# A change to a kernel

A Trainium2 kernel in raw Bass. Each change is traced through the code before it is run; then its result is given, and at the end why.

## The inputs

From the reference program:

~~~python
D_MODEL = 1024
BATCH = 1
SEQ = 256
DEPTH = 2
HEAD_DIM = 64
MOBA_HEADS = 8
DSA_HEADS = 8
MOBA_BLOCK = 256
MOBA_TOPK = 3
MOBA_QCHUNK = 32
DSA_TOPK = 256
DSA_QBLOCK = 128
IDX_HEADS = 4
IDX_DIM = 64
REL_BUCKETS = 32
REL_MAX_DIST = 1024
MLA_HEADS = 16
MLA_Q_RANK = 384
MLA_KV_RANK = 256
MLA_NOPE = 64
MLA_ROPE = 32
MLA_V = 64
MLA_QK = MLA_NOPE + MLA_ROPE
MLA_QBLOCK = 128
ROPE_BASE = 10000.0
D_FF_DENSE = 2816
N_EXPERTS = 8
TOP_K = 2
D_FF_EXPERT = 3584
EPS = 1e-6
EVEN_IN_SIZES = [MOBA_HEADS * HEAD_DIM] * 3 + [DSA_HEADS * HEAD_DIM] * 3 + [IDX_HEADS * IDX_DIM, IDX_DIM, IDX_HEADS]
D_IN_EVEN = sum(EVEN_IN_SIZES)
ODD_IN_SIZES = [MLA_Q_RANK, MLA_KV_RANK, MLA_ROPE]
D_IN_ODD = sum(ODD_IN_SIZES)
kernel_name = "hybrid_moba_dsa_mla_moe"
_drawn_inputs = setup_inputs
def setup_inputs(seed: int = 0) -> dict:
    key = jax.random.key(seed)
    ks = iter(jax.random.split(key, 40))
    f32 = jnp.float32
    def w(shape, fan_in):
        return jax.random.normal(next(ks), shape, f32) * (fan_in ** -0.5)
    def gain(shape):
        return 1.0 + 0.1 * jax.random.normal(next(ks), shape, f32)
    NE = (DEPTH + 1) // 2
    NO = DEPTH // 2
    return {
        "x": jax.random.normal(next(ks), (BATCH, SEQ, D_MODEL), f32),
        "rel_bias": 0.5 * jax.random.normal(next(ks), (REL_BUCKETS, MOBA_HEADS + DSA_HEADS), f32),
        "mix_norm_e": gain((NE, D_MODEL)),
        "w_in_e": w((NE, D_MODEL, D_IN_EVEN), D_MODEL),
        "moba_q_norm": gain((NE, HEAD_DIM)),
        "moba_k_norm": gain((NE, HEAD_DIM)),
        "dsa_q_norm": gain((NE, HEAD_DIM)),
        "dsa_k_norm": gain((NE, HEAD_DIM)),
        "w_out_e": w((NE, (MOBA_HEADS + DSA_HEADS) * HEAD_DIM, D_MODEL), (MOBA_HEADS + DSA_HEADS) * HEAD_DIM),
        "ffn_norm_e": gain((NE, D_MODEL)),
        "w_gate_e": w((NE, D_MODEL, D_FF_DENSE), D_MODEL),
        "w_up_e": w((NE, D_MODEL, D_FF_DENSE), D_MODEL),
        "w_down_e": w((NE, D_FF_DENSE, D_MODEL), D_FF_DENSE),
        "mix_norm_o": gain((NO, D_MODEL)),
        "w_in_o": w((NO, D_MODEL, D_IN_ODD), D_MODEL),
        "q_a_norm": gain((NO, MLA_Q_RANK)),
        "kv_a_norm": gain((NO, MLA_KV_RANK)),
        "w_uq": w((NO, MLA_Q_RANK, MLA_HEADS * MLA_QK), MLA_Q_RANK),
        "w_ukv": w((NO, MLA_KV_RANK, MLA_HEADS * (MLA_NOPE + MLA_V)), MLA_KV_RANK),
        "mla_q_norm": gain((NO, MLA_QK)),
        "mla_k_norm": gain((NO, MLA_QK)),
        "w_out_o": w((NO, MLA_HEADS * MLA_V, D_MODEL), MLA_HEADS * MLA_V),
        "ffn_norm_o": gain((NO, D_MODEL)),
        "w_router": w((NO, D_MODEL, N_EXPERTS), D_MODEL),
        "b_router": 0.01 * jax.random.normal(next(ks), (NO, N_EXPERTS), f32),
        "w_gate_o": w((NO, N_EXPERTS, D_MODEL, D_FF_EXPERT), D_MODEL),
        "w_up_o": w((NO, N_EXPERTS, D_MODEL, D_FF_EXPERT), D_MODEL),
        "w_down_o": w((NO, N_EXPERTS, D_FF_EXPERT, D_MODEL), D_FF_EXPERT),
    }
def setup_inputs(seed=0):
    import zlib
    import numpy as np
    out = dict(_drawn_inputs(seed))
    spreads = {}
    factors = {}
    for name, (base, spread) in spreads.items():
        noise = np.random.default_rng([zlib.crc32(name.encode()), seed]).standard_normal(out[name].shape)
        drawn = base * np.exp(spread * noise) if base else spread * noise
        out[name] = __import__('jax').numpy.asarray(drawn.astype(out[name].dtype))
    for name, factor in factors.items():
        out[name] = (out[name] * factor).astype(out[name].dtype)
    return out
~~~

## The kernel

This version passes the check below. Parts that the changes do not touch are left out, as marked.

~~~python
import concourse.bass as bass
from concourse import mybir
from contextlib import ExitStack
P = 128
S = 256
TT = S // P
D = 1024
DC = D // P
HD = 64
NH = 16
IDXH = 4
BUCKETS = 32
# ... lines 13 to 32 left out
NT = 512
# ... lines 34 to 48 left out
def hybrid_trunk(nc, x, rel_bias, mix_norm_e, w_in_e, moba_q_norm, moba_k_norm, dsa_q_norm,
# ... lines 50 to 57 left out
    def plan(aps):
        first = len(chunks)
        chunks.extend(aps)
        return first
# ... lines 62 to 64 left out
    C_OUTE = plan([rows(w_out_e, kh * 512, 4, n * NT, NT) for kh in range(2) for n in range(2)])
# ... lines 66 to 76 left out
    with ExitStack() as ctx:
        sems = {}
        def sem(name):
            if name not in sems:
                sems[name] = ctx.enter_context(nc.semaphore(name))
            return sems[name]
# ... lines 83 to 89 left out
        a_hi = sb("a_hi", [P, DC, S], f32r)
        a_lo = sb("a_lo", [P, DC, S], f32r)
# ... lines 92 to 132 left out
        mix_hi, z2 = place(z1, "mix_hi", [P, DC // 2, S], f32r)
        mix_lo, _ = place(z2, "mix_lo", [P, DC // 2, S], f32r)
# ... lines 135 to 175 left out
        PS = ctx.enter_context(nc.psum_tensor("PS", [P, 8, NT], f32))
        bias_dram = nc.dram_tensor("bias_scratch", [16, LOG], f32)
        raw_full = [sem(f"raw_full{i}") for i in range(RAW)]
        hi_done, lo_done, mm_done = sem("hi_done"), sem("lo_done"), sem("mm_done")
# ... lines 180 to 219 left out
        def _(sp):
# ... lines 221 to 257 left out
            def pair_weights(p, k0, large_e, small_e):
                for k in range(k0, PAIR_CHUNKS):
# ... lines 260 to 286 left out
        def _(act):
# ... lines 288 to 299 left out
            def norm_evac(q, half):
                for c in (2 * half, 2 * half + 1):
                    act.wait_ge(sem("norm_t"), 4 * q + c + 1)
                    for d in range(2):
                        dc = 2 * c + d
                        nc.scalar.activation(a_hi[:, dc, :], PS[:, 4 + c, d * S:(d + 1) * S], ACT.Copy,
# ... lines 306 to 320 left out
            def pair_step(s):
                if s >= 3:
                    p = s - 3
                    act.wait_ge(sem("at_pv"), 2 * p + 2)
                    nc.scalar.activation(mix_hi[:, p, :] if p < 4 else a_hi[:, p, :], PS[:, 7, 0:S], ACT.Copy)\
                        .then_inc(sem("at_ohi"), 1)
                if 2 <= s < NH // 2 + 2:
                    for h in (2 * s - 4, 2 * s - 3):
                        act.wait_ge(sem("at_tr"), h + 1)
                        if h >= 2:
                            act.wait_ge(sem("at_pv"), h - 1)
                        nc.scalar.activation(pT[:, h % 2, :], PS[:, 6, 0:LOG], ACT.Copy).then_inc(sem("at_pt"), 1)
# ... lines 333 to 339 left out
            def heads(h0, n, logits, probs_t):
                for s in range(n + 4):
# ... lines 342 to 355 left out
                    if s >= 4 and (h0 + s - 4) % 2:
                        h = h0 + s - 4
                        act.wait_ge(sem("at_pv"), h + 1)
                        nc.scalar.activation(a_hi[:, h // 2 % 8, :], PS[:, h // 2 % 2, 0:S], ACT.Copy)\
# ... lines 360 to 377 left out
            def qk_evac(m):
                for half in range(2):
                    act.wait_ge(sem("qk_tr"), 2 * m + half + 1)
                    bank = turn_bank(m, half)
                    src = PS[:, bank, :].rearrange("p (d t) -> p d t", d=2)
                    if m == 0:
                        if half == 0:
                            ins = nc.scalar.activation(iqT[:, :, :], src, ACT.Copy)
                        else:
                            ins = nc.scalar.activation(ikT[:, :], PS[:, bank, 0:S], ACT.Copy)
# ... lines 388 to 431 left out
            pair_step(2)
# ... lines 433 to 436 left out
            pair_step(3)
            root(5)
            pair_exp(3)
            split_to(C_OUTE + 1)
            qk_evac(4)
            pair_step(4)
            pair_exp(4)
            split_to(C_OUTE + 2)
            for s in (5, 6):
                pair_step(s)
                pair_exp(s)
            split_to(C_OUTE + 3)
            pair_step(7)
            pair_exp(7)
            split_to(C_OUTE + 4)
            for s in (8, 9, 10):
                pair_step(s)
# ... lines 454 to 491 left out
            def lat_evac(ds):
                for d in ds:
                    bank, off = ((4, 0), (4, S), (5, 0), (6, 0), (6, S))[d]
                    act.wait_ge(sem("lat_tr"), bank - 3)
                    nc.scalar.activation(lat_hi[:, d, :], PS[:, bank, off:off + S], ACT.Copy,
# ... lines 497 to 547 left out
            heads(NH, NH, lg1, pT1)
# ... lines 549 to 559 left out
            def gathered(n):
                for h in range(2):
                    act.wait_ge(sem("moe_gath"), 2 * n + h + 1)
                    nc.scalar.activation(a_hi[:, 4 * h:4 * h + 4, 0:P],
                                         PS[:, 4 + h, :].rearrange("p (d t) -> p d t", d=4), ACT.Copy)\
                        .then_inc(sem("moe_xhi"), 1)
            def gathered_small(p):
                act.wait_ge(sem("sm_gath"), p + 1)
                nc.scalar.activation(a_hi[:, :, P:P + HALF], PS[:, 5, :].rearrange("p (d t) -> p d t", d=DC), ACT.Copy)\
                    .then_inc(sem("sm_xhi"), 1)
            def result(i, done, bank, weight, dst=y_hi):
                act.wait_ge(mm_done, C_MOE + done + i * EXPERT_CHUNKS)
                nc.scalar.activation(dst[:, :].rearrange("p (a n) -> p a n", a=2), PS[:, bank:bank + 2, :], ACT.Copy,
# ... lines 573 to 688 left out
        def _(dve):
# ... lines 690 to 722 left out
            def norm_split(q, half):
                for c in (2 * half, 2 * half + 1):
                    dve.wait_ge(sem("norm_hi"), 8 * q + 2 * c + 2)
                    for d in range(2):
                        dc = 2 * c + d
                        nc.vector.scalar_tensor_tensor(out=a_lo[:, dc, :], in0=PS[:, 4 + c, d * S:(d + 1) * S],
                                                       scalar=gain[:, 8 * q + dc:8 * q + dc + 1],
                                                       in1=a_hi[:, dc, :].bitcast(f32), op0=ALU.mult,
# ... lines 731 to 747 left out
            def pair_logits(s):
                for h in (2 * s, 2 * s + 1):
# ... lines 750 to 752 left out
                    bank = PS[:, 4 + h % 2, :]
                    for t, (a, b) in enumerate(((0, P), (P, LOG))):
                        out, top = lg[:, h % 4, a:b], nm[:, h, 2 + t:3 + t]
                        if h >= 8:
                            ins = nc.vector.tensor_tensor(out, bank[:, a:b], brev[:, h, 0:b - a][:, ::-1], ALU.add)
                        else:
                            ins = nc.vector.tensor_tensor_reduce(out, bank[:, a:b], brev[:, h, 0:b - a][:, ::-1],
# ... lines 760 to 775 left out
            def pair_low(p):
                dve.wait_ge(sem("at_ohi"), p + 1)
                high, low = (mix_hi, mix_lo) if p < 4 else (a_hi, a_lo)
                nc.vector.tensor_tensor(low[:, p, :], PS[:, 7, 0:S], high[:, p, :], ALU.subtract).then_inc(sem("at_olo"), 1)
            def heads(h0, n, logits, bias):
                for s in range(n + 5):
                    if s < n:
# ... lines 783 to 786 left out
                        bank = PS[:, 4 + h % 2, :]
                        for t, (a, b) in enumerate(((0, P), (P, LOG))):
                            out, top = logits[:, h % 4, a:b], nm[:, h, 2 + t:3 + t]
                            if bias and h >= 8:
                                ins = nc.vector.tensor_tensor(out, bank[:, a:b], brev[:, h, 0:b - a][:, ::-1], ALU.add)
                            else:
                                ins = nc.vector.tensor_tensor_reduce(
                                    out, bank[:, a:b], brev[:, h, 0:b - a][:, ::-1] if bias else mask[:, a:b],
# ... lines 795 to 810 left out
                    if s >= 5 and (h0 + s - 5) % 2:
                        h = h0 + s - 5
                        dve.wait_ge(sem("at_ohi"), h // 2 + 1)
                        nc.vector.tensor_tensor(a_lo[:, h // 2 % 8, :], PS[:, h // 2 % 2, 0:S], a_hi[:, h // 2 % 8, :],
                                                ALU.subtract).then_inc(sem("at_olo"), 1)
# ... lines 816 to 833 left out
            def index_tile():
# ... lines 835 to 837 left out
                nc.vector.tensor_tensor(idxn[:, :, 320:384], pair[:, :, 256:320], token_scale(0, [P, TT, HD]), ALU.mult)
                nc.vector.scalar_tensor_tensor(out=st[:, 16:24].rearrange("p (t h) -> p t h", t=TT), in0=pair[:, :, 320:324],
                                               scalar=HD ** -0.5 * IDXH ** -0.5, in1=token_scale(0, [P, TT, IDXH]),
                                               op0=ALU.mult, op1=ALU.mult).then_inc(sem("tile_read"), 1)
                dve.wait_ge(sem("brow_mm"), 1)
                nc.vector.tensor_copy(brow[:, :], PS[0:16, 7, 0:LOG]).then_inc(sem("brow_set"), 1)
            def value_tile(n):
                dve.wait_ge(mm_done, C_IN + 2 * n + 2)
                nc.vector.tensor_tensor(v0[:, :, (n // 6) * NT:(n // 6 + 1) * NT], pair_of(n), token_scale(0, [P, TT, NT]),
                                        ALU.mult).then_inc(sem("tile_read"), 1)
            def mean_squares(n):
                m = IN_TURN[n]
                dve.wait_ge(sem("sq_set"), m)
                nc.vector.tensor_reduce(st[:, 80:96], sq[:, :, :].rearrange("p t (h d) -> p (t h) d", d=HD), AX.X, ALU.add)\
                    .then_inc(sem("sq_read"), 1)
                dve.wait_ge(sem("sq_read"), m)
                nc.vector.scalar_tensor_tensor(out=st[:, 48:64].rearrange("p (t h) -> p t h", t=TT),
                                               in0=st[:, 80:96].rearrange("p (t h) -> p t h", t=TT), scalar=1.0 / HD,
                                               in1=nst[:, 0, 13:15].unsqueeze(2).to_broadcast([P, TT, 8]),
                                               op0=ALU.mult, op1=ALU.add).then_inc(sem("qk_ms"), 1)
            def normal_tile(n):
                m = IN_TURN[n]
                dve.wait_ge(sem("qk_rt"), m)
                step(nc.vector.reciprocal(st[:, 48:64], st[:, 64:80]))
                if m >= 3:
                    dve.wait_ge(sem("qk_tr"), 2 * (m - 1))
                nc.vector.tensor_tensor(qn[:, m % 2, :, :].rearrange("p t (h d) -> p t h d", d=HD),
                                        pair_of(n).rearrange("p t (h d) -> p t h d", d=HD),
                                        st[:, 48:64].rearrange("p (t h) -> p t h", t=TT).unsqueeze(3).to_broadcast([P, TT, 8, HD]),
                                        ALU.mult).then_inc(sem("tile_read"), 1)
            def index_score(h):
                dve.wait_ge(sem("idx_relu"), h + 1)
                for t, (a, b) in enumerate(((0, P), (P, LOG))):
                    if h:
                        dve.wait_ge(sem("idx_acc"), 2 * h - 1 + t)
                    nc.vector.scalar_tensor_tensor(out=score[:, a:b], in0=relu[:, h % 2, a:b],
                                                   scalar=st[:, 16 + 4 * t + h:17 + 4 * t + h],
                                                   in1=(score[:, a:b] if h else cst[:, K_MASK + a:K_MASK + b]),
                                                   op0=ALU.mult, op1=ALU.add).then_inc(sem("idx_acc"), 1)
            split_to(C_IN + 4)
            index_tile()
            split_to(C_IN + 6)
            mean_squares(1)
            normal_tile(1)
            split_to(C_IN + 7)
            dve.wait_ge(sem("cst_in"), 16)
            index_score(0)
            index_score(1)
            split_to(C_IN + 8)
            mean_squares(2)
            index_score(2)
            index_score(3)
            dve.wait_ge(sem("idx_acc"), 2 * IDXH)
            normal_tile(2)
            split_to(C_IN + 9)
            top_rounds(0, 2)
            split_to(C_IN + 10)
            top_rounds(2, 4)
            value_tile(3)
            split_to(C_IN + 11)
            top_rounds(4, 5)
            dve.wait_ge(sem("bias_in"), 16)
            pair_logits(0)
            split_to(C_IN + 12)
            top_rounds(5, 6)
            pair_logits(1)
            mean_squares(4)
            pair_norm(0)
            normal_tile(4)
            split_to(C_IN + 13)
            pair_logits(2)
            pair_norm(1)
# ... lines 910 to 940 stand in the diff
                nc.vector.tensor_tensor(half, half, result, ALU.add).then_inc(sem("resid"), 1)
            def residuals(q, c_out):
                split_to(c_out + 3)
                dve.wait_ge(mm_done, c_out + 2 + (q == 1))
                residual(0, PS[:, 0:2, :])
                split_to(c_out + 5)
                norm_split(q, 0)
                if q == 1:
                    split_to(c_out + 6)
                dve.wait_ge(mm_done, c_out + 4)
                residual(1, PS[:, 2:4, :])
                norm_split(q, 1)
                norm_scale(q)
            residuals(1, C_OUTE)
            def ff_evac(j):
                for k in range(FB0[j], FB0[j + 1]):
                    dve.wait_ge(sem("ff_hi"), k + 1)
                    nc.vector.tensor_tensor(act_lo[:, 2 * k:2 * k + 2, :],
                                            PS[:, 4 + k % 4, :].rearrange("p (d t) -> p d t", d=2),
                                            act_hi[:, 2 * k:2 * k + 2, :], ALU.subtract).then_inc(sem("ff_lo"), 1)
            for k in range(4 * FF_TILES + 4):
                split_to(max(nsplit[0], C_FF + k + 1))
                if k % 4 == 1 and k >= 5:
                    j = (k - 5) // 4
                    w = FF_W[j]
                    dve.wait_ge(sem("gate_read"), j + 1)
                    dve.wait_ge(mm_done, C_FF + 4 * j + 4)
                    if j >= 2:
                        dve.wait_ge(sem("ff_tr"), FB0[j - 1])
                    for t in range(TT):
                        ins = nc.vector.scalar_tensor_tensor(out=hn[:, j % 2, t, 0:w], in0=PS[:, 2 + t, 0:w],
                                                             scalar=nst[:, 1, 10 + t:11 + t], in1=sg[:, t, 0:w],
                                                             op0=ALU.mult, op1=ALU.mult)
                    ins.then_inc(sem("up_read"), 1)
                if k % 4 == 3 and k >= 7:
                    ff_evac((k - 7) // 4)
            split_to(C_LAT + 1)
            dve.wait_ge(sem("down_half"), 1)
            residual(0, PS[:, 0:2, :])
            split_to(C_LAT + 2)
            dve.wait_ge(mm_done, C_LAT)
            residual(1, PS[:, 2:4, :])
            norm_split(2, 0)
            split_to(C_LAT + 3)
            norm_split(2, 1)
            norm_scale(2)
            split_to(C_LAT + 4)
            def lat_split(ds):
                for d in ds:
                    bank, off = ((4, 0), (4, S), (5, 0), (6, 0), (6, S))[d]
                    dve.wait_ge(sem("lat_hi"), (2, 2, 3, 5, 5)[d])
                    nc.vector.scalar_tensor_tensor(out=lat_lo[:, d, :], in0=PS[:, bank, off:off + S],
                                                   scalar=gain[:, G_QA + d:G_QA + d + 1],
                                                   in1=lat_hi[:, d, :].bitcast(f32), op0=ALU.mult, op1=ALU.subtract)\
                        .then_inc(sem("lat_lo"), 1)
            dve.wait_ge(sem("lat_ss"), 2)
            nc.vector.scalar_tensor_tensor(out=st[:, 30:32], in0=st[:, 24:26], scalar=1.0 / QR, in1=nst[:, 2, 13:15],
                                           op0=ALU.mult, op1=ALU.add).then_inc(sem("lat_ms"), 1)
            dve.wait_ge(sem("lat_rt"), 1)
            step(nc.vector.reciprocal(st[:, 44:46], st[:, 34:36]))
            for t in range(TT):
                ins = nc.vector.tensor_scalar(latn[:, t, 0:QR], PS[:, t, 0:QR], st[:, 44 + t:45 + t], None, ALU.mult)
            ins.then_inc(sem("lat_n"), 1)
            split_to(C_HEADS + 2)
            lat_split((0, 1, 2))
            dve.wait_ge(sem("lat_ss"), 6)
            nc.vector.scalar_tensor_tensor(out=st[:, 32:34], in0=st[:, 26:28], scalar=1.0 / KVR, in1=nst[:, 2, 13:15],
                                           op0=ALU.mult, op1=ALU.add).then_inc(sem("lat_ms"), 1)
            dve.wait_ge(sem("lat_rt"), 2)
            step(nc.vector.reciprocal(st[:, 46:48], st[:, 36:38]))
            for t in range(TT):
                nc.vector.tensor_scalar(kpe[:, t, :], PS[:, 2 + t, KVR:KVR + ROPE], nst[:, 2, 10 + t:11 + t], None, ALU.mult)
# ... lines 1013 to 1074 left out
            heads(NH, NH, lg1, False)
# ... lines 1076 to 1187 left out
            def gathered(n):
                for h in range(2):
                    dve.wait_ge(sem("moe_xhi"), 2 * n + h + 1)
                    nc.vector.tensor_tensor(a_lo[:, 4 * h:4 * h + 4, 0:P], PS[:, 4 + h, :].rearrange("p (d t) -> p d t", d=4),
                                            a_hi[:, 4 * h:4 * h + 4, 0:P], ALU.subtract).then_inc(sem("moe_xlo"), 1)
            def gathered_small(p):
                dve.wait_ge(sem("sm_xhi"), p + 1)
                nc.vector.tensor_tensor(a_hi[:, :, P + HALF:2 * P], PS[:, 5, :].rearrange("p (d t) -> p d t", d=DC),
                                        a_hi[:, :, P:P + HALF], ALU.subtract).then_inc(sem("sm_xlo"), 1)
            def last_esplit(k):
                c = C_MOE + k
                i = 2 * (PAIRS - 1)
                for half in range(2):
# ... lines 1201 to 1205 left out
                    part = lambda w: w.rearrange("p (k n) -> p k n", k=2)[:, :, cols]
                    nc.vector.tensor_tensor(part(w_lo[:, c % RAW, :]), part(raw[:, c % RAW, :]), part(w_hi[:, c % STG, :]),
# ... lines 1208 to 1222 left out
            def result(i, bank, weight, hi=y_hi, lo=y_lo):
                dve.wait_ge(sem("moe_yhi"), i + 1)
                nc.vector.scalar_tensor_tensor(out=lo[:, :].rearrange("p (a n) -> p a n", a=2), in0=PS[:, bank:bank + 2, :],
# ... lines 1226 to 1234 left out
            def back(i, small=False):
                dst, weight, bank = (back_s, 91, 5) if small else (backT, 90, 4)
                dve.wait_ge(sem("moe_turn"), i + 1)
                nc.vector.tensor_reduce(st[:, weight:weight + 1], PS[:, bank, 0:S], AX.X, ALU.add)
                nc.vector.tensor_scalar(dst[:, :], PS[:, bank, 0:S], 0.0, None, ALU.is_gt).then_inc(sem("moe_back"), 1)
# ... lines 1240 to 1327 left out
            dve.wait_ge(sem("count_set"), 1)
            by_size()
            small_picks(0)
            for k in range(2, ELEAD):
                esplit(0, k)
            gates()
            combine()
            for p in range(PAIRS):
                pair(p, p < PAIRS - 1)
            most = dve.value_load(need[0:1, NE:NE + 1], min_val=-S, max_val=S)
            with dve.If(most > 0):
                with dve.Fori(0, NE) as e:
                    i = e + NE
                    tokens = dve.value_load(need[0:1, bass.ds(e, 1)], min_val=-S, max_val=S)
                    with dve.If(tokens > 0):
                        picks(i, P)
                        gated_picks(pickg, i, e, P)
                        for k in range(ELEAD):
                            esplit(i, k)
                        gathered(e + PAIRS)
                        alone(i, e + PAIRS)
                    with dve.Else():
                        dve.drain()
                        dve.sem_inc(lo_done, EXPERT_CHUNKS)
                        dve.sem_inc(sem("moe_pick"), 1)
                        dve.sem_inc(sem("moe_pickg"), 1)
                        dve.sem_inc(sem("moe_xlo"), 2)
                        dve.sem_inc(sem("moe_back"), 1)
                        dve.sem_inc(sem("moe_mul"), FE_TILES)
                        dve.sem_inc(sem("moe_alo"), FE_TILES)
                        dve.sem_inc(sem("moe_ylo"), 1)
                        dve.sem_inc(sem("moe_add"), 4)
        @block.gpsimd
        def _(pool):
            def heads(h0, n, logits):
                for h in range(h0, h0 + n):
                    pool.wait_ge(sem("at_rcp"), h + 1)
                    nc.gpsimd.tensor_scalar(logits[:, h % 4, P:LOG], logits[:, h % 4, P:LOG], rs[:, h, 3:4], None,
                                            ALU.mult).then_inc(sem("at_norm"), 1)
            for m, src in enumerate((mla_q_norm, mla_k_norm)):
                pool.dma_start(grow[G_MLA + m:G_MLA + m + 1, :].rearrange("r (a n) -> r a n", a=2),
                               src[:, 0:64].unsqueeze(1).to_broadcast([1, 2, 64])).then_inc(sem("rows_in"), 16)
            for m, src in enumerate((moba_q_norm, moba_k_norm, dsa_q_norm, dsa_k_norm)):
                pool.dma_start(grow[G_HEAD + m:G_HEAD + m + 1, :].rearrange("r (a n) -> r a n", a=2),
                               src.unsqueeze(1).to_broadcast([1, 2, HD])).then_inc(sem("rows_in"), 16)
            pool.wait_ge(sem("brow_set"), 1)
            pool.dma_start(bias_dram[:, :], brow[:, :]).then_inc(sem("bias_out"), 16)
            pool.wait_ge(sem("bias_out"), 16)
            with nc.allow_non_contiguous_dma(reason="a window of the table for each partition"):
                pool.dma_start(brev[:, :, :], bass.AP(bias_dram, 0, [[1, P], [LOG, NH], [1, S]]))\
                    .then_inc(sem("bias_in"), 16)
            pool.dma_start(gate_bias[:, :], b_router.to_broadcast([P, NE])).then_inc(sem("bias8_in"), 16)
            heads(0, NH, lg)
            pool.wait_ge(sem("resid"), 4)
            pool.dma_start(gbc[:, 0, :], mla_q_norm[:, 64:QKD].to_broadcast([P, ROPE])).then_inc(sem("gbc_in"), 16)
            pool.dma_start(gbc[:, 1, :], mla_k_norm[:, 64:QKD].to_broadcast([P, ROPE])).then_inc(sem("gbc_in"), 16)
            pool.wait_ge(sem("grp_sqread"), 2 * GROUPS)
            pool.dma_start(ffg[:, :], ffn_norm_o.to_broadcast([P, D])).then_inc(sem("ffg_in"), 16)
            heads(NH, NH, lg1)
            pool.wait_ge(sem("hn_set"), 2)
            nc.gpsimd.memset(y_hi[:, :].bitcast(f32), 0.0)
            nc.gpsimd.memset(backT[:, :].bitcast(f32), 0.0)
            nc.gpsimd.memset(y_lo[:, :].bitcast(f32), 0.0).then_inc(sem("moe_ylo"), 1)
        @block.tensor
        def _(pe):
            def high(dst, xh, xl, wh, first):
                nc.tensor.matmul(dst, xh, wh, start=first, stop=False)
                nc.tensor.matmul(dst, xl, wh, start=False, stop=False)
            def low(dst, xh, wl, last):
                return nc.tensor.matmul(dst, xh, wl, start=False, stop=last)
            def chunk(c, kn, n, body):
                pe.wait_ge(hi_done, c + 1)
# ... lines 1400 to 1412 stand in the diff
                            low_ready()
                        for k in range(kn):
                            ins = low(PS[:, bank + t, 0:n], xh[:, k0 + k, t * P:(t + 1) * P], lo[:, k, :], last and k == kn - 1)
                        if t == 0 and amid is not None:
                            amid()
                    return ins
                chunk(c, kn, n, body)
            def project(c0, nchunks, kn, n, bank, xh=a_hi, xl=a_lo, x0=0, norm=None):
                for q in range(nchunks):
                    part(c0 + q, q == 0, q == nchunks - 1, x0 + q * kn, kn, n, bank, xh, xl, norm)
            def norm_turn(q, half):
                if q:
                    pe.wait_ge(sem("resid"), 2 * (q - 1) + half + 1)
                else:
                    pe.wait_ge(sem(f"x_in{half}"), 16)
                for c in (2 * half, 2 * half + 1):
                    for d in range(2):
                        for t in range(TT):
                            dc = 2 * c + d
                            ins = nc.tensor.transpose(PS[:, 4 + c, d * S + t * P:d * S + (t + 1) * P],
                                                      X[:, t, dc * P:(dc + 1) * P], ident)
                    ins.then_inc(sem("norm_t"), 1)
            def pair_mix(p):
                pe.wait_ge(sem("at_pt"), 2 * p + 2)
                if p % 4 == 0:
                    pe.wait_ge(sem("tile_read"), 4 if p == 0 else 7)
                if p >= 1:
                    pe.wait_ge(sem("at_olo"), p)
                dst = [PS[64 * r:64 * r + 64, 7, 0:S] for r in range(2)]
                v = [v0[:, :, (2 * p + r) * HD:(2 * p + r + 1) * HD] for r in range(2)]
                for r in range(2):
                    nc.tensor.matmul(dst[r], v[r][:, 0, :], pT[:, r, 0:S], start=True, stop=False)
                for r in range(2):
                    nc.tensor.matmul(dst[r][:, P:S], v[r][:, 1, :], pT[:, r, S:LOG], start=False, stop=True)\
                        .then_inc(sem("at_pv"), 1)
            def head_turn(h):
                pe.wait_ge(sem("at_norm0"), h + 1)
                pe.wait_ge(sem("at_norm"), h + 1)
                if h >= 1:
                    pe.wait_ge(sem("at_pt"), h)
                for k in range(3):
                    ins = nc.tensor.transpose(PS[:, 6, k * P:(k + 1) * P], lg[:, h % 4, k * P:(k + 1) * P], ident)
                ins.then_inc(sem("at_tr"), 1)
            def pair_step(s):
                if s >= 3:
                    pair_mix(s - 3)
                if 2 <= s < NH // 2 + 2:
                    head_turn(2 * s - 4)
                if s < NH // 2:
                    if s >= 1:
                        pe.wait_ge(sem("at_add"), 2 * s)
                    q = [qT0[HD * r:HD * r + HD, s, :] for r in range(2)]
                    k = [kT0[HD * r:HD * r + HD, s, :] for r in range(2)]
                    for r in range(2):
                        nc.tensor.matmul(PS[:, 4 + r, 0:P], q[r][:, 0:P], k[r][:, 0:P], start=True, stop=True)
                    for r in range(2):
                        nc.tensor.matmul(PS[:, 4 + r, P:LOG], q[r][:, P:S], k[r], start=True, stop=True)\
                            .then_inc(sem("at_qk"), 1)
                if 2 <= s < NH // 2 + 2:
                    head_turn(2 * s - 3)
            def heads(h0, n, q_of, k_of, v_of, probs_t):
                for s in range(n + 4):
                    if s < n:
                        h = h0 + s
                        if h >= 2:
                            pe.wait_ge(sem("at_add"), h - 1)
                        bank = PS[:, 4 + h % 2, :]
                        nc.tensor.matmul(bank[:, 0:P], q_of(h, 0), k_of(h)[:, 0:P], start=True, stop=True)
                        nc.tensor.matmul(bank[:, P:LOG], q_of(h, 1), k_of(h), start=True, stop=True).then_inc(sem("at_qk"), 1)
                    if 3 <= s <= n + 2:
                        h = h0 + s - 3
                        pe.wait_ge(sem("at_norm0"), h + 1)
# ... lines 1485 to 1491 left out
                    if s >= 4:
                        h = h0 + s - 4
                        pe.wait_ge(sem("at_pt"), h + 1)
                        if h >= 4 and h % 2 == 0:
                            pe.wait_ge(sem("at_olo"), h // 2 - 1)
# ... lines 1497 to 1505 left out
                pe.wait_ge(sem("gains_in"), 16 * N_GAINS)
                pe.wait_ge(sem("rows_in"), 16 * (2 + 4))
                nc.tensor.transpose(PS[:, 2, 0:G_ROWS], grow[:, :], cst[0:G_ROWS, K_ID:K_ID + G_ROWS])\
                    .then_inc(sem("gain_tr"), 1)
            def turn_heads(m):
                if m == 2:
                    pe.wait_ge(sem("idx_relu"), IDXH)
                    pe.wait_ge(sem("qk_evac"), 2)
                for half in range(2):
                    bank = turn_bank(m, half)
                    for d in range(2 if (m or half == 0) else 1):
                        for t in range(TT):
                            f = (2 * half + d) * P
                            src = qn[:, m % 2, t, f:f + P] if m else idxn[:, t, f:f + P]
                            ins = nc.tensor.transpose(PS[:, bank, d * S + t * P:d * S + (t + 1) * P], src, ident)
                    ins.then_inc(sem("qk_tr"), 1)
            def turn_after(n):
                if IN_TURN[n] is not None:
                    pe.wait_ge(sem("tile_read"), n + 1)
                    turn_heads(IN_TURN[n])
            def tile(n, kh, amid=None):
                if kh == 0:
                    if n >= 2:
                        pe.wait_ge(sem("tile_read"), n - 1)
                    elif n == 0:
                        pe.wait_ge(sem("gain0_copy"), 1)
                    elif n == 1:
                        pe.wait_ge(sem("gain_copy"), 1)
                    if n == 6:
                        pe.wait_ge(sem("qk_evac"), 8)
                part(C_IN + 2 * n + kh, kh == 0, kh == 1, 4 * kh, 4, IN_TILES[n][1], 2 * (n % 2), norm=0, amid=amid)
            def index_logits(h):
                r = HD * (h % 2)
                if h >= 2:
                    pe.wait_ge(sem("idx_relu"), h - 1)
                nc.tensor.matmul(PS[:, 4 + h % 2, 0:P], iqT[r:r + HD, h // 2, 0:P], ikT[r:r + HD, 0:P], start=True, stop=True)
                nc.tensor.matmul(PS[:, 4 + h % 2, P:LOG], iqT[r:r + HD, h // 2, P:S], ikT[r:r + HD, :], start=True, stop=True)\
                    .then_inc(sem("idx_mm"), 1)
            tile(0, 0, lambda: norm_turn(0, 1))
            turn_gains()
            tile(0, 1)
            pe.wait_ge(sem("buckets_in"), 32)
            pe.wait_ge(sem("ones_set"), 1)
            nc.tensor.matmul(PS[0:16, 7, 0:LOG], bias_in[:, LOG:LOG + 16], bias_in[:, 0:LOG], start=True, stop=True)\
                .then_inc(sem("brow_mm"), 1)
            tile(1, 0)
            tile(1, 1)
            turn_after(0)
            tile(2, 0)
            pe.wait_ge(sem("qk_evac"), 2)
            index_logits(0)
            index_logits(1)
            tile(2, 1)
            index_logits(2)
            index_logits(3)
            pe.wait_ge(sem("brow_set"), 1)
            turn_after(1)
            tile(3, 0)
            tile(3, 1)
            turn_after(2)
            tile(4, 0)
            pe.wait_ge(sem("qk_evac"), 6)
            pair_step(0)
            tile(4, 1)
            pair_step(1)
            tile(5, 0)
            pair_step(2)
            tile(5, 1)
            turn_after(4)
            pair_step(3)
            tile(6, 0, lambda: turn_after(5))
            pe.wait_ge(sem("qk_evac"), 10)
# ... lines 1578 to 1585 stand in the diff
            def last_heads(hi, lo, low_ready):
                low_ready()
                for k in range(4):
                    pe.wait_ge(sem("at_olo"), 5 + k)
                    for t in range(TT):
                        high(PS[:, t, 0:NT], a_hi[:, 4 + k, t * P:(t + 1) * P], a_lo[:, 4 + k, t * P:(t + 1) * P],
                             hi[:, k, :], False)
                        ins = low(PS[:, t, 0:NT], a_hi[:, 4 + k, t * P:(t + 1) * P], lo[:, k, :], k == 3)
                return ins
            chunk(C_OUTE + 2, 4, NT, last_heads)
            part(C_OUTE + 3, False, True, 4, 4, NT, 2, amid=lambda: norm_turn(1, 0))
            def turn_ff(j):
                pe.wait_ge(sem("up_read"), j + 1)
                for k in range(FB0[j], FB0[j + 1]):
                    if k >= 4:
                        pe.wait_ge(sem("ff_lo"), k - 3)
                    for d in range(2):
                        for t in range(TT):
                            f = (2 * (k - FB0[j]) + d) * P
                            ins = nc.tensor.transpose(PS[:, 4 + k % 4, d * S + t * P:d * S + (t + 1) * P],
                                                      hn[:, j % 2, t, f:f + P], ident)
                    ins.then_inc(sem("ff_tr"), 1)
            part(C_FF, True, False, 0, 4, FF_W[0], 0, norm=1)
            norm_turn(1, 1)
            part(C_FF + 1, True, False, 0, 4, FF_W[0], 2)
            part(C_FF + 2, False, True, 4, 4, FF_W[0], 0, norm=1)
            part(C_FF + 3, False, True, 4, 4, FF_W[0], 2)
            for j in range(1, FF_TILES):
                pe.wait_ge(sem("gate_read"), j)
                project(C_FF + 4 * j, 2, 4, FF_W[j], 0)
                turn_ff(j - 1)
                project(C_FF + 4 * j + 2, 2, 4, FF_W[j], 2)
            pe.wait_ge(sem("gate_read"), FF_TILES)
            pe.wait_ge(sem("up_read"), FF_TILES)
            for q in range(FFD // 256):
                pe.wait_ge(sem("ff_lo"), q + 1)
                def body(hi, lo, low_ready):
                    for half in range(2):
                        cols = slice(half * NT, (half + 1) * NT)
                        for t in range(TT):
                            for k in range(2):
                                f = 2 * q + k
                                high(PS[:, 2 * half + t, :], act_hi[:, f, t * P:(t + 1) * P], act_lo[:, f, t * P:(t + 1) * P],
                                     hi[:, k, cols], f == 0)
                        if half == 0:
                            low_ready()
                        for t in range(TT):
                            for k in range(2):
                                f = 2 * q + k
                                ins = low(PS[:, 2 * half + t, :], act_hi[:, f, t * P:(t + 1) * P], lo[:, k, cols],
                                          f == FFD // P - 1)
                        if half == 0 and q == FFD // 256 - 1:
                            ins.then_inc(sem("down_half"), 1)
                    return ins
                chunk(C_FD + q, 2, D, body)
                if q == 1:
                    turn_ff(FF_TILES - 1)
            norm_turn(2, 0)
            part(C_LAT, True, False, 0, 4, LAT[0][1], 0, norm=2)
            norm_turn(2, 1)
            part(C_LAT + 1, False, True, 4, 4, LAT[0][1], 0, norm=2)
            project(C_LAT + 2, 2, 4, LAT[1][1], 2)
            def turn_lat(ds):
                for d in ds:
                    bank, off = ((4, 0), (4, S), (5, 0), (6, 0), (6, S))[d]
                    for t in range(TT):
                        ins = nc.tensor.transpose(PS[:, bank, off + t * P:off + (t + 1) * P], latn[:, t, d * P:(d + 1) * P], ident)
                    if d in (1, 2, 4):
                        ins.then_inc(sem("lat_tr"), 1)
            pe.wait_ge(sem("lat_n"), 1)
            turn_lat((0, 1, 2))
            pe.wait_ge(sem("lat_lo"), 3)
# ... lines 1658 to 1690 left out
            heads(NH, NH, lambda h, t: qkT[0:QKD, h - NH, t * P:(t + 1) * P],
                  lambda h: qkT[0:QKD, h - NH, S:2 * S],
                  lambda h, t: v1[:, t, (h - NH) * 64:(h - NH + 1) * 64], pT1)
            pe.wait_ge(sem("at_olo"), NH)
            project(C_OUTO, 2, 4, NT, 0)
            part(C_OUTO + 2, True, False, 0, 4, NT, 2)
            norm_turn(3, 0)
            part(C_OUTO + 3, False, True, 4, 4, NT, 2)
# ... lines 1699 to 1734 left out
            def turn_pick(i, small=False):
                pe.wait_ge(sem("moe_pickg"), i + 1)
                bank, gated = (5, pickg_s) if small else (4, pickg)
                for t in range(TT):
                    ins = nc.tensor.transpose(PS[:, bank, t * P:(t + 1) * P], gated[:, t, :], ident)
# ... lines 1740 to 1754 left out
            def last_chunk():
# ... lines 1756 to 1761 left out
                for w, low, early, late in ((hi, False, sem("end_hi"), hi_done), (lo, True, sem("end_lo"), lo_done)):
                    for half in range(2):
# ... lines 1764 to 1767 left out
                        for kk in range(2):
                            ins = products(PS[:, half, :], es[:, f0 + kk, :], None, w[:, kk, half * NT:(half + 1) * NT],
                                           low, False, kk == 1)
                        if low:
                            ins.then_inc(mm_done if half else sem("end_mm"), 1)
            def bring_back(n, small=None, slots=backT):
                pe.wait_ge(sem("moe_ylo"), n + 1)
                for s in range(4):
                    t, half = s // 2, s % 2
                    cols = slice(half * NT, (half + 1) * NT)
                    if s == 3 and small is not None:
# ... lines 1779 to 1782 left out
            def echunk(i, k, kn, body):
                c = C_MOE + k
                hi = w_hi[:, c % STG, :].rearrange("p (k n) -> p k n", k=kn)
                lo = w_lo[:, c % RAW, :].rearrange("p (k n) -> p k n", k=kn)
# ... lines 1787 to 1790 left out
            def products(dst, xh, xl, w, low, first, last):
                if low:
                    return nc.tensor.matmul(dst, xh, w, start=False, stop=last)
                ins = nc.tensor.matmul(dst, xh, w, start=first, stop=False)
                return ins if xl is None else nc.tensor.matmul(dst, xl, w, start=False, stop=False)
            def gate_up(kl, w, low, dst, xh, xl):
                if kl < DOWN - 4:
                    for kk in range(2):
                        dc = 2 * (kl % 4) + kk
                        for half in range(2):
                            ins = products(PS[:, dst[kl // 4 % 2] + half, :], xh(dc), xl(dc), w[:, kk, half * NT:(half + 1) * NT],
                                           low, dc == 0, dc == DC - 1)
                else:
                    for kk in range(4):
                        dc = 4 * (kl % 2) + kk
                        ins = products(PS[:, dst[2 + kl // 2 % 2], :], xh(dc), xl(dc), w[:, kk, :], low, dc == 0, dc == DC - 1)
                return ins
            def down(kl, w, low, bank, xh, xl):
                for kk in range(2):
                    f = 2 * (kl - DOWN) + kk
                    for half in range(2):
                        ins = products(PS[:, bank + half, :], xh(f), xl(f), w[:, kk, half * NT:(half + 1) * NT],
                                       low, f == 0, f == FFE // P - 1)
                return ins
            def large_body(kl, w, low, down_bank):
                if kl < DOWN:
                    return gate_up(kl, w, low, (2, 0, 4, 5), lambda dc: a_hi[:, dc, 0:P], lambda dc: a_lo[:, dc, 0:P])
                return down(kl, w, low, down_bank, lambda f: e_hi[:, f, :], lambda f: e_lo[:, f, :])
            def small_body(kl, w, low):
                if kl < DOWN:
                    return gate_up(kl, w, low, (2, 0, 0, 1), lambda dc: a_hi[:, dc, P:2 * P], lambda dc: None)
# ... lines 1822 to 1996 left out
~~~

## The check

Each version is built for the chip and then run in the instruction-level simulator with its race detector on. The run must end, and the outputs must be finite and agree with the reference within bounds. A version can fail by a data race, a semaphore race, a deadlock, NaN or inf, wrong values, a read of memory that it has not written, or a refusal by the build. The simulator fills memory that was never written with NaN and refuses most reads of bytes that still belong to an earlier tile. The race detector takes semaphore waits and drains, with what follows from them, as order. Queue order serves between TensorE's matmuls and transposes, except in the row-tile case below; on another engine it does not order a compute instruction's write after an earlier compute instruction's read, whatever the distance. It also counts as data races, when nothing orders them, two engines on one PSUM bank and 32-partition quadrant, reads included; two matmuls from different row tiles of one tiling mode into one bank and quadrant; and two Pool instructions in which different Q7 cores both read or both write the same 16 partitions, the cores being counted from each operand's start partition. A wait on an engine's compute instruction covers its earlier compute instructions. Most reads of SBUF or PSUM bytes last written under another tensor's name are refused, padding included.

## Change 1, to the kernel above

~~~diff
--- before.py
+++ after.py
@@ -910,31 +910,32 @@
             top_rounds(6, 7)
             split_to(C_IN + 14)
             mean_squares(5)
+            pair_low(0)
             pair_logits(3)
             normal_tile(5)
             pair_norm(2)
-            pair_low(0)
             split_to(C_OUTE + 1)
             top_rounds(7, 8)
             step(nc.vector.tensor_scalar(dmask[:, :], score[:, :], TAKEN / 2, MASKED, ALU.is_gt, ALU.mult))
+            pair_low(1)
             pair_logits(4)
             pair_norm(3)
-            pair_low(1)
             split_to(C_OUTE + 2)
+            pair_low(2)
             pair_logits(5)
             pair_norm(4)
-            pair_low(2)
             value_tile(6)
+            pair_low(3)
             pair_logits(6)
             pair_norm(5)
-            pair_low(3)
             split_to(C_OUTE + 3)
+            pair_low(4)
             pair_logits(7)
             pair_norm(6)
-            pair_low(4)
             split_to(C_OUTE + 4)
+            pair_low(5)
             pair_norm(7)
-            for p in (5, 6, 7):
+            for p in (6, 7):
                 pair_low(p)
             def residual(n, result):
                 half = X[:, :, n * NT:(n + 1) * NT]
@@ -1400,13 +1401,15 @@
                 hi = w_hi[:, c % STG, 0:kn * n].rearrange("p (k n) -> p k n", k=kn)
                 lo = w_lo[:, c % RAW, 0:kn * n].rearrange("p (k n) -> p k n", k=kn)
                 body(hi, lo, lambda: pe.wait_ge(lo_done, c + 1)).then_inc(mm_done, 1)
-            def part(c, first, last, k0, kn, n, bank, xh=a_hi, xl=a_lo, norm=None, amid=None):
+            def part(c, first, last, k0, kn, n, bank, xh=a_hi, xl=a_lo, norm=None, amid=None, heads=None):
                 def body(hi, lo, low_ready):
                     for t in range(TT):
                         for k in range(kn):
                             kk = k0 + k
                             if norm is not None and t == 0:
                                 pe.wait_ge(sem("norm_lo"), 8 * norm + kk + 1)
+                            if heads is not None and t == 0:
+                                pe.wait_ge(sem("at_olo"), kk + 1)
                             high(PS[:, bank + t, 0:n], xh[:, kk, t * P:(t + 1) * P], xl[:, kk, t * P:(t + 1) * P],
                                  hi[:, k, :], first and k == 0)
                         if t == 0:
@@ -1578,8 +1581,8 @@
             pair_step(4)
             tile(6, 1, lambda: pair_step(5))
             pair_step(6)
-            pe.wait_ge(sem("at_olo"), 4)
-            part(C_OUTE, True, False, 0, 4, NT, 0, mix_hi, mix_lo, amid=lambda: pair_step(7))
+            pe.wait_ge(sem("tile_read"), 7)
+            part(C_OUTE, True, False, 0, 4, NT, 0, mix_hi, mix_lo, amid=lambda: pair_step(7), heads=True)
             part(C_OUTE + 1, True, False, 0, 4, NT, 2, mix_hi, mix_lo, amid=lambda: pair_step(8))
             pair_step(9)
             pair_step(10)
~~~

### Trace

1. Hunks, in order.
 - DVE order: `pair_low(0)` to `pair_low(4)` each move ahead of `pair_logits(3)` to `pair_logits(7)`; `pair_low(5)` moves ahead of `pair_norm(7)`; the loop keeps 6 and 7. Touched: bank 7, mix_hi/mix_lo or a_hi/a_lo, at_ohi, at_olo.
 - `part` gains `heads=None` and a wait `at_olo >= kk + 1` at t == 0.
 - Before C_OUTE, the wait `at_olo >= 4` becomes `tile_read >= 7`, and `heads=True` is passed. Touched: banks 0 and 1, mix_hi, mix_lo.

2. Count of at_olo. The calls are 0, 1, 2, 3, 4, 5, then 6 and 7: each once, in ascending order. `at_olo` still reaches 8, and `pair_low(p)` still gives value p + 1. `last_heads` waits 5 to 8 and keeps its meaning.

3. Does `pair_low(0)` block too early? It waits `at_ohi >= 1`, from ACT `pair_step(3)`, whose first act is `at_pv >= 2`. That comes from PE `pair_mix(0)`, at the head of PE `pair_step(3)`, needing `at_pt >= 2` and `tile_read >= 4`. ACT `pair_step(2)` gives at_pt 2 after `head_turn(0)` and `head_turn(1)`; PE step 2 needs at_add 4, given by `pair_logits(1)`. Those heads need pair_norm(0), done. PE then passes `turn_after(4)` with tile_read 5 from `normal_tile(4)`, done. ACT lines 433 to 436 are left out; `root(5)` and `pair_exp(3)` print after `pair_step(3)`, so neither `pair_logits(3)` nor `normal_tile(5)` is asked for first by a printed line. It closes.

4. `pair_low(1)`: ACT `pair_step(4)` follows `pair_exp(3)` (logits 3, done), `split_to(C_OUTE + 1)` and `qk_evac(4)`. DVE has itself passed `split_to(C_OUTE + 1)`, whose low split follows ACT's high. `qk_evac(4)` needs `turn_after(5)`, tile_read 6, from `normal_tile(5)`, done. PE step 4 needs at_pt 4 (heads 2 and 3, pair_norm(1)) and at_olo 1, both earlier. No cycle.

5. Middle: `pair_low(2)` needs ACT `pair_step(5)`, after `pair_exp(4)` (logits 4, done) and `split_to(C_OUTE + 2)`, which DVE has matched. PE step 5 runs amid tile(6, 1): at_pt 6, at_olo 2, both satisfied. `pair_low(3)` needs PE step 6: at_pt 8 from heads 6 and 7 with pair_norm(3), at_olo 3 from `pair_low(2)`. ACT step 6 follows `pair_exp(5)`, logits 5 done. `value_tile(6)` precedes and needs only mm_done of tile(6, 1), whose amid step 5 needs at_add 10, from logits 4.

6. Last trips. `pair_low(4)` needs PE step 7, amid C_OUTE. Before it, PE waits tile_read 7 (`value_tile(6)`) and at_olo 1 to 4 (`pair_low(3)`), all ahead in DVE order; QK 7 needs at_add 14, from `pair_logits(6)`. `pair_low(5)` needs PE step 8: at_pt 12, at_olo 5, and heads 10 and 11 normalised by pair_norm(5). PE step 9's `head_turn(14)` needs pair_norm(7), which runs before `pair_low(6)`. Step 10 needs at_olo 7. The chain ends.

7. Is any order lost at banks 0 and 1? Tile 6 used `2 * (6 % 2)` = 0, and `value_tile(6)` reads those banks. Formerly at_olo 4 came after that read. The new `tile_read >= 7` is the increment on that very read. Without it the per-k waits would not cover the read: at_olo 1 to 3 precede it. The replacement closes that.

8. mix_lo and mix_hi reads in C_OUTE: kk = 0..3 waits at_olo 1..4 before `high` at t == 0. The t == 1 matmuls and the `low` products follow those waits on the same PE stream. at_olo p + 1 follows at_ohi p + 1, so the high half is covered. C_OUTE+1 comes later on PE. The name `heads` shadows a function that `body` does not call; `project` passes norm in its old position.

9. Bank 7: `pair_low(p)` reads after ACT's copy through at_ohi, and `pair_mix(p + 1)` waits at_olo p + 1 before writing. The Trainium skill's bank × quadrant collision rule is met.

10. Does the earlier mix_lo write hit a live tenant? The `place` zones are left out. The work it overtakes uses lg, nm, rs, brev, dmask, st and qn. The printed code uses lg, brev and st later; qn is read by `turn_after(5)`, which the old order did not hold before `pair_low(0)` either. sq's read by `mean_squares(5)` is waited on with `sq_read`. Nothing printed shows an overlap. For a_hi[4..7] and a_lo, at_pv 10 follows all of PE's tile reads.

11. Weighing. No cycle appears, and each moved read has its wait. The riskiest access is C_OUTE's first write of bank 0 against `value_tile(6)`, closed by `pe.wait_ge(sem("tile_read"), 7)`. The arithmetic is unchanged. The forecast is a pass, with the unseen placement as the residual risk.

Verdict before the run: it passes the check (chance of passing: 90 in 100).

### Result

The version passed the check.

## Why change 1 passed

A near version failed with a data race:

~~~text
PsumBankConflict: PSUM bank conflict (core 0): PE WRITE(PS) and the earlier DVE READ(PS) both use PSUM bank 0, partitions 0-31, and nothing orders them: the earlier instruction is DVE instruction #189 and engine PE is only synchronized with DVE instructions through #188.
Prior Instruction I-4928 : DVE TensorTensor wait:S[mm_done]>=14 out=[dt.float32@v0_51_set+512:[[2048, 128], [1024, 2], [1, 512]]] in=[dt.float32@PS_set:[[4096, 128], [1, 1024]], dt.float32@nst_set+10:[[60, 128], [1, 2], [0, 512]]] op=AluOpType.mult  update:S[tile_read]++1
[cut]
~~~

From that version to this one:

~~~diff
--- before.py
+++ after.py
@@ -1582,4 +1582,5 @@
             tile(6, 1, lambda: pair_step(5))
             pair_step(6)
+            pe.wait_ge(sem("tile_read"), 7)
             part(C_OUTE, True, False, 0, 4, NT, 0, mix_hi, mix_lo, amid=lambda: pair_step(7), heads=True)
             part(C_OUTE + 1, True, False, 0, 4, NT, 2, mix_hi, mix_lo, amid=lambda: pair_step(8))
~~~

The weak spot is PSUM bank 0 at the start of `C_OUTE`; bank 1 is first written at t == 1, after `at_olo >= 4`. Tile 6 leaves its result in both (from bank `2 * (n % 2)` = 0), and `value_tile(6)` reads both banks through `pair_of(n)`. The old blanket `at_olo >= 4` covered that read, because `pair_low(3)` stood after `value_tile(6)`. In the near version the first matmul into bank 0 waits only for `at_olo >= 1`. By then `pair_step(6)` has taken PE through `at_olo >= 3` and the turns of heads 8 and 9. All of these come from DVE work ahead of `value_tile(6)`; `at_olo >= 4` comes only at kk = 3, after writes for kk = 0 to 2.

`pe.wait_ge(sem("tile_read"), 7)` closes the gap: the seventh `tile_read` is carried by that very read. The near version differs only by this line. Its message names DVE #189, reading 1024 PSUM columns and incrementing `tile_read` after `mm_done` >= 14, with PE synchronized only through #188. That is `value_tile(6)`. The check and the Trainium skill's PSUM page both forbid two engines on one bank and quadrant unordered.

The moved `pair_low` calls add no cycle in the printed lines: each waits on an `at_ohi` whose PE and ACT chain needs only DVE work already issued. The per-chunk waits `kk + 1` keep each mix operand complete before its read.

On a chip. No chip run of this version is shown, and a pass in the simulator leaves that open.

The trace in hindsight. The forecast was right. Step 7 decided it: it tied `tile_read >= 7` to the `value_tile(6)` read and said the per-k waits alone would not cover that read, which the near version's message confirms. Step 3 rested partly on ACT lines left out before `pair_step(3)`, and step 10 on the unseen `place` zones; steps 4 to 6 also lean on `pair_norm`, `pair_exp` and `split_to`, whose bodies are not printed. The pass settles for the simulator that the earlier `pair_low` calls neither deadlock nor overwrite a live tenant.

To carry over. When one blanket wait is split into per-chunk waits, list every other access the old wait ordered, such as the last read of the PSUM banks about to be rewritten, and check that a wait before the first write still covers each.
